# A change to a kernel

A Trainium2 kernel in Tile for eight cores. Each change is traced through the code before it is run; then its result is given, and at the end why.

## The inputs

From the reference program:

~~~python
D_MODEL = 1024
BATCH = 1
SEQ = 256
DEPTH = 2
CHUNK = 64
Q_BLOCK = 128
MEM_LEN = 256
BRANCH_W = D_MODEL // 2
HEAD_DIM = 64
D_RNN = BRANCH_W
RNN_BLOCKS = 8
RNN_BLOCK_W = D_RNN // RNN_BLOCKS
CONV_W = 4
RG_C = 8.0
DSA_HEADS = BRANCH_W // HEAD_DIM
DSA_LATENT = 128
IDX_HEADS = 8
IDX_DIM = 64
TOPK_MAX = 256
FOX_HEADS = BRANCH_W // HEAD_DIM
MEM_HEADS = 4
MEM_HEAD_DIM = 128
NUM_BUCKETS = 32
MAX_DISTANCE = 128
D_FF = 2816
N_BRANCH = 3
EPS = 1e-6
NEG = -1e30
IN_SPLITS = (D_RNN, D_RNN,
             DSA_HEADS * HEAD_DIM, DSA_LATENT, IDX_HEADS * IDX_DIM, IDX_DIM, IDX_HEADS,
             FOX_HEADS * HEAD_DIM, FOX_HEADS * HEAD_DIM, FOX_HEADS * HEAD_DIM, FOX_HEADS,
             D_MODEL, D_MODEL, D_MODEL)
D_IN = sum(IN_SPLITS)
kernel_name = 'hybrid_chunk_causal_rglru_dsa_fox_block'
~~~

The reference program's inputs, by name, type and shape, before any split over the cores:

~~~text
x: bfloat16 [1, 256, 1024]
mem: bfloat16 [1, 256, 1024]
ffn1_norm: bfloat16 [2, 1024]
ffn1_w_gu: bfloat16 [2, 1024, 5632]
ffn1_w_down: bfloat16 [2, 2816, 1024]
mix_norm: bfloat16 [2, 1024]
w_in: bfloat16 [2, 1024, 6864]
conv_w: bfloat16 [2, 4, 512]
conv_b: bfloat16 [2, 512]
rg_wa: bfloat16 [2, 8, 64, 64]
rg_ba: bfloat16 [2, 512]
rg_wx: bfloat16 [2, 8, 64, 64]
rg_bx: bfloat16 [2, 512]
rg_lambda: bfloat16 [2, 512]
kv_norm: bfloat16 [2, 128]
w_uk: bfloat16 [2, 8, 64, 128]
w_uv: bfloat16 [2, 8, 128, 64]
forget_bias: bfloat16 [2, 8]
w_branch: bfloat16 [2, 3, 512, 1024]
w_out: bfloat16 [2, 1024, 1024]
xattn_norm: bfloat16 [2, 1024]
mem_norm: bfloat16 [2, 1024]
w_mq: bfloat16 [2, 1024, 512]
w_mkv: bfloat16 [2, 1024, 1024]
w_mo: bfloat16 [2, 512, 1024]
ffn2_norm: bfloat16 [2, 1024]
ffn2_w_gu: bfloat16 [2, 1024, 5632]
ffn2_w_down: bfloat16 [2, 2816, 1024]
t5_bias: bfloat16 [32, 8]
final_norm: bfloat16 [1024]
~~~

## The kernel

This version passes the check below. Parts that the changes do not touch are left out, as marked.

~~~python
import numpy as np
import ml_dtypes
import concourse.bass as bass
from concourse import mybir
F32 = mybir.dt.float32
BF = mybir.dt.bfloat16
FH = mybir.dt.float16
ACT = mybir.ActivationFunctionType
ALU = mybir.AluOpType
AX = mybir.AxisListType
ALL = ("core_a", "core_b", "hbm")
GROUPS = [list(range(8))]
# ... lines 13 to 16 left out
SENT = -2e30
# ... lines 18 to 36 left out
def _bucket(rel):
# ... lines 38 to 42 left out
    for i, lo in enumerate((12, 16, 23, 32, 46, 64, 91)):
# ... lines 44 to 46 left out
C_ID, C_ONE, C_CM, C_I4, C_E, C_SEL, C_T5 = 0, 128, 256, 384, 416, 928, 944
C_REP = 944 + 512
C_END = C_REP + 128
def _consts():
# ... lines 51 to 54 left out
    c[:, C_CM:C_CM + 128] = np.where(s <= t, 0.0, NEG)
# ... lines 56 to 64 left out
    adm = np.zeros((8, 256), np.float32)
    hot = np.zeros((8, 8, 128), np.float32)
    for r in range(8):
        adm[r, 64 * (r // 2 + 1):] = NEG
        hot[r, r, :] = 1.0
    b = ml_dtypes.bfloat16
    return c.astype(b), adm.astype(b), hot.astype(b)
def kernel(tc, ins, outs):
    nc = tc.nc
    out = outs[0]
    G, T = nc.gpsimd, nc.tensor
# ... lines 76 to 93 left out
    V, S = InOrder(nc.vector), InOrder(nc.scalar)
# ... lines 95 to 97 left out
    d_hot = nc.inline_tensor(hot_np, name="k_hot")
    pid = nc.sync.partition_id()
# ... lines 100 to 106 left out
    with ExitStack() as es:
        cp = es.enter_context(tc.sbuf_pool(name="cp", bufs=1))
# ... lines 109 to 111 left out
        a1 = es.enter_context(tc.sbuf_pool(name="a1", bufs=1))
        ap = es.enter_context(tc.sbuf_pool(name="ap", bufs=2))
        dp = es.enter_context(tc.tile_pool(name="dp", bufs=1, space=bass.MemoryType.DRAM))
        pp = es.enter_context(tc.psum_pool(name="pp", bufs=7))
        pw = es.enter_context(tc.psum_pool(name="pw", bufs=1))
        def ps(shape, dt=F32):
            return pp.tile(shape, dt, name="ps", tag="ps")
# ... lines 119 to 124 left out
        def mm(o, l, r, start=True, stop=True, **kw):
            return on_pe(T.matmul(o, lhsT=l, rhs=r, start=start, stop=stop, **kw))
        def tr(o, i, idn):
            return on_pe(T.transpose(o, i, idn))
        def warm(n):
            if not n:
                return
            w = pw.tile([128, 512], F32, name="pw")
            for _ in range(n):
                m = T.matmul(w[:], lhsT=xt[:, 0, 0:128], rhs=xt[:, 0, 0:512], start=True, stop=True)
                on_pe(m)
        def ld(o, i, anchor=None, eng=None):
            d = (eng or nc.sync).dma_start(out=o, in_=i)
            gate(d, anchor)
            return d
        xt = cp.tile([128, 2, 1024], BF, name="xt", tag="xt")
        for a in range(2):
            ld(xt[:, a, :], ins["x"][0, 128 * a:128 * a + 128, :])
        gsa = cp.tile([16, 128], BF, name="gsa")
        ld(gsa[:], ins["ffn1_norm"][:, :].rearrange("l (k p) -> (l k) p", p=128), eng=nc.scalar)
        cb = cp.tile([128, C_CM], BF, name="cb")
        ld(cb[:], d_const[:, 0:C_CM], eng=nc.scalar)
        cb2 = cp.tile([128, 176], BF, name="cb2")
        ld(cb2[:, 0:160], d_const[:, C_CM:C_CM + 160], eng=G)
        ld(cb2[:, 160:176], d_const[:, C_SEL:C_SEL + 16], eng=G)
        cb3 = cp.tile([32, C_END - C_E], BF, name="cb3")
        ld(cb3[:], d_const[0:32, C_E:C_END], eng=G)
        C3 = lambda c0, c1: cb3[:, c0 - C_E:c1 - C_E]
        CC = lambda p0, p1, c0, c1: cb2[p0:p1, c0 - C_CM:c1 - C_CM]
        ident = cb[:, C_ID:C_ID + 128]
        ones = cb[:, C_ONE:C_ONE + 128]
        gst = cp.tile([72, 128], BF, name="gst")
        NORMS = ["mix_norm", "xattn_norm", "mem_norm", "ffn2_norm"]
        for i, n in enumerate(NORMS):
            ld(gst[16 * i:16 * i + 16, :], ins[n][:, :].rearrange("l (k p) -> (l k) p", p=128), eng=G)
        ld(gst[64:72, :], ins["final_norm"][:].rearrange("(k p) -> k p", p=128), eng=G)
        vst = cp.tile([16, 64], BF, name="vst")
        ld(vst[0:8, :], ins["conv_w"][:, :, :].rearrange("l j c -> (l j) c"), eng=G)
        for i, n in enumerate(["conv_b", "rg_ba", "rg_bx", "rg_lambda"]):
            ld(vst[8 + 2 * i:10 + 2 * i, :], ins[n][:, :], eng=G)
        wax = cp.tile([64, 2, 2, 64], BF, name="wax")
        ld(wax[:, :, 0, :], ins["rg_wa"][:, 0].rearrange("l c d -> c l d"), eng=G)
        ld(wax[:, :, 1, :], ins["rg_wx"][:, 0].rearrange("l c d -> c l d"), eng=G)
        wuk = cp.tile([64, 2, 128], BF, name="wuk")
        ld(wuk[:], ins["w_uk"][:, 0].rearrange("l d c -> d l c"), eng=G)
        wuv = cp.tile([128, 2, 64], BF, name="wuv")
        ld(wuv[:], ins["w_uv"][:, 0].rearrange("l c d -> c l d"), eng=G)
        fb = cp.tile([8, 2], BF, name="fb")
        ld(fb[:], ins["forget_bias"][:, :].rearrange("l h -> h l"), eng=G)
        kvr = cp.tile([2, 128], BF, name="kvr")
        ld(kvr[:], ins["kv_norm"][:, :], eng=G)
        t5c = cp.tile([32, 1], BF, name="t5c")
        ld(t5c[:], ins["t5_bias"][:, :], eng=G)
        kp = lambda a: a.rearrange("(k p) n -> p k n", p=128)
        def load_gu(which, l, anchor):
            gu = wf.tile([128, 8, 2, FS], BF, name="gu")
            src = ins[f"ffn{which}_w_gu"]
            for z in range(2):
                for kh in range(2):
                    v = src[l, kh * 512:(kh + 1) * 512, bass.ds(pid * FS + z * DFF, FS)]
# ... lines 185 to 202 left out
        def load_wx(l, anchor):
            wx = wp.tile([128, 8, 200], BF, name="wx")
            for z in (2, 0, 1):
                ld(wx[:, :, 64 * z:64 * z + 64], kp(w_in[l, :, bass.ds(pid * 64 + O_XR + 512 * z, 64)]), anchor)
                if z == 2:
                    ld(wx[:, :, 192:200], kp(w_in[l, :, O_F:O_F + 8]), anchor)
            return wx
        def load_wc(l, anchor):
            wc = wp.tile([128, 8, 320], BF, name="wc")
            ld(wc[:, :, 192:320], kp(w_in[l, :, O_CKV:O_CKV + 128]), anchor)
            for z in range(3):
                ld(wc[:, :, 64 * z:64 * z + 64], kp(w_in[l, :, bass.ds(pid * 64 + O_QC + 512 * z, 64)]), anchor)
            return wc
        def load_gates(l, anchor):
            wg = wp.tile([128, 8, 3, 128], BF, name="wg")
            for z in range(3):
                ld(wg[:, :, z, :], kp(w_in[l, :, bass.ds(pid * 128 + O_G + 1024 * z, 128)]), anchor)
            return wg
        def load_out(l, anchor):
            wb0 = wp.tile([128, 8, 128], BF, name="wb0")
            wb1 = wp.tile([64, 8, 128], BF, name="wb1")
            wb = [wb0[64:128], wb1[:], wb0[0:64]]
            for z, b in enumerate((2, 1, 0)):
                ld(wb[z], ins["w_branch"][l, b].rearrange("(r p) n -> p r n", p=64), anchor)
            wo = wp.tile([128, 1024], BF, name="wo")
            ld(wo[:], ins["w_out"][l], anchor)
            return wb, wo
        def load_mq(l, a0, a1_):
            mq = wp.tile([128, 8, 512], BF, name="mq", tag="mq")
            for h, a in enumerate((a0, a1_)):
                ld(mq[:, 4 * h:4 * h + 4], kp(ins["w_mq"][l, 512 * h:512 * h + 512]), a)
            return mq
        def load_mo(l, anchor):
            mo = wp.tile([128, 4, 1024], BF, name="mo")
            for h in range(2):
                ld(mo[:, 2 * h:2 * h + 2], kp(ins["w_mo"][l, 256 * h:256 * h + 256]), anchor)
            return mo
        xo = cp.tile([32, 1024], BF, name="xo")
        ld(xo[:], ins["x"][0, bass.ds(pid * 32, 32), :])
        ffn1_w = (load_gu(1, 0, None), load_dn(1, 0, None))
        mt = cp.tile([128, 2, 1024], BF, name="mt")
        ld(mt[:], ins["mem"][0].rearrange("(a p) d -> p a d", p=128))
        w1a = wp.tile([128, 8, 136], BF, name="w1")
        ld(w1a[:, :, 64:136], kp(w_in[0, :, O_KI:O_KI + 72]))
# ... lines 247 to 254 stand in the diff
        S.preload_act_table_set("natural_log_exp_and_others")
        idf = cp.tile([128, 128], FH, name="idf")
        def table(name, anchor):
            i = S.preload_act_table_set(name)
            after(i, anchor)
            return i
        LN, TANH = "natural_log_exp_and_others", "exp_and_others"
        def rsqrt(o, i, inv):
            n = o.shape[0]
            S.activation(o, i, ACT.Ln, scale=inv, bias=epsc[0:n])
            return S.activation(o, o, ACT.Exp, scale=-0.5)
        def rsqrt_newton(o, i, inv):
            n = list(o.shape)
            t = ap.tile(n, F32, name="nwt")
            u = ap.tile(n, F32, name="nwu")
            I = mybir.dt.int32
            V.tensor_scalar(t[:], i, inv, EPS, ALU.mult, ALU.add)
            V.tensor_scalar(o.bitcast(I), t[:].bitcast(I), -0.5, float(0x5f3759df), ALU.mult, ALU.add)
            for _ in range(3):
                V.tensor_tensor(u[:], o, o, ALU.mult)
                V.scalar_tensor_tensor(u[:], u[:], -0.5, t[:], ALU.mult, ALU.mult)
                V.scalar_tensor_tensor(o, u[:], 1.5, o, ALU.add, ALU.mult)
        def transposed(src, n, name):
            p = ps([128, n], BF)
            tr(p[:], src[:], ident[0:n, 0:n])
            g = cp.tile([128, n], F32, name=name)
            V.tensor_copy(g[:], p[:])
            return g
        gT = {}
        def gain(name, l):
            if name == "ffn1_norm":
                return gTa[:, 8 * l:8 * l + 8]
            if "g" not in gT:
                gT["g"] = transposed(gst, 72, "gTb")
            i = 64 if name == "final" else NORMS.index(name) * 16 + l * 8
            return gT["g"][:, i:i + 8]
# ... lines 291 to 294 left out
        def rows_T(xn, cols):
            tp = ps([128, 8, 128], FH)
            for k in range(8):
                tr(tp[:, k, :], xn[:, cols(k)], idf[:])
            return tp
        warm(2)
# ... lines 301 to 304 left out
        for a in range(2):
            V.tensor_tensor_reduce(junk[0][:, 0:512].bitcast(BF), xt[:, a, 0:512], xt[:, a, 0:512], 1.0, 0.0,
                                   ALU.mult, ALU.add, accum_out=ssh[:, 0, a:a + 1])
            S.activation(junk[1][:, 0:512].bitcast(BF), xt[:, a, 512:1024], ACT.Square, accum_out=ssh[:, 1, a:a + 1])
            if a == 0:
                V.tensor_copy(idf[:], ident)
        V.tensor_tensor(ss0[:], ssh[:, 0], ssh[:, 1], ALU.add)
        gTa = transposed(gsa, 16, "gTa")
        warm(3)
# ... lines 314 to 317 left out
        for a in range(2):
            tp = [ps([128, 4, 128], FH) for _ in range(2)]
            for k in range(8):
                tr(tp[k // 4][:, k % 4, :], xns[a][:, 128 * k:128 * k + 128], idf[:])
            src = [t[:].rearrange("p k (r t) -> p k r t", r=4) for t in tp]
            dst = [h0[i][:, 4 * a:4 * a + 4, :].rearrange("p r (k t) -> p k r t", k=4) for i in range(2)]
            V.tensor_tensor(dst[0], src[0], g[:, 0:4, None, None].broadcast_to([128, 4, 4, 32]), ALU.mult)
            for k in range(4):
                e0 = S.activation(dst[1][:, k], src[1][:, k], ACT.Copy, scale=g[:, 4 + k:5 + k])
        table(TANH, e0)
        warm(1)
        rep = cp.tile([32, 128], F32, name="rep")
        V.tensor_copy(rep[:], C3(C_REP, C_REP + 128))
        h_all = h0
        def own_rows():
            xsh = xp.tile([128, 256], F32, name="xsh")
            tpo = ps([128, 8, 32], BF)
            for k in range(8):
                tr(tpo[:, k, :], xo[:, 128 * k:128 * k + 128], ident[0:32, 0:32])
# ... lines 337 to 343 left out
        REPEAT, SPLIT = {"repeat": "R p f -> S p R f"}, {"rearrange": "R p (S f) -> S p R f"}
        def exchange2(moves):
            with tc.collective(replica_groups=GROUPS, shared_outs=[m[0] for m in moves], sems=len(moves)) as cc:
                ns = [cc.remote_dma_broadcast_einops(o, i, remote_sem=r, **how)
                      for (o, i, how), r in zip(moves, cc.sems)]
                for (o, _, _), r, n in zip(moves, cc.sems, ns):
                    cc.wait_inc(r, n, acquire=[o])
        def gather_h(hown):
            o = [ap.tile([128, 8, 128], FH, name=f"hall{i}") for i in range(2)]
            exchange2([(o[i][:], hown[:, 128 * i:128 * i + 128], REPEAT) for i in range(2)])
# ... lines 354 to 360 left out
        def add_reduced(recv, scale, x_old):
            xn = xp.tile([128, 256], F32, name="xsh")
            first = None
            for i in range(2):
                c = slice(128 * i, 128 * i + 128)
                p = ps([128, 128])
                for s in range(8):
                    m = mm(p[:], ident, recv[i][:, s, :], s == 0, s == 7)
                    first = first or m
                V.scalar_tensor_tensor(xn[:, c], p[:], scale, x_old[:, c], ALU.mult, ALU.add)
# ... lines 371 to 373 left out
        def norm_own(x, g, odt=FH, split=False, tanh_next=False, w2=7, fill=None):
            sq = ap.tile([128, 256], BF, name="sq")
            xg = a1.tile([128, 8, 32], F32, name="xg")
            for i in range(2):
                c = slice(128 * i, 128 * i + 128)
                S.activation(sq[:, c], x[:, c], ACT.Square)
                V.tensor_tensor(xg[:, 4 * i:4 * i + 4], x[:, c].rearrange("p (k t) -> p k t", k=4),
                                g[:, 4 * i:4 * i + 4, None].broadcast_to([128, 4, 32]), ALU.mult)
            warm(2)
            p = ps([128, 32])
            for k in range(8):
                mm(p[:], ones, sq[:, 32 * k:32 * k + 32], k == 0, k == 7)
# ... lines 386 to 388 left out
            warm(w2)
            e = rsqrt(r[:], p[:], 1.0)
            if tanh_next:
                table(TANH, e)
            rb = r[:, None, :].broadcast_to([128, 8, 32])
            if split:
                hl = a1.tile([128, 2, 8, 32], FH, name="hl")
                nrm[0] = V.tensor_tensor(hl[:, 0], xg[:], rb, ALU.mult)
                V.tensor_tensor(xg[:], xg[:], rb, ALU.mult)
                V.tensor_tensor(hl[:, 1], xg[:], hl[:, 0], ALU.subtract)
                return hl[:, 0].rearrange("p k t -> p (k t)"), hl
            h = a1.tile([128, 256], odt, name="hown" if odt == FH else "hfin")
            for i in range(2):
                nrm[0] = V.tensor_tensor(h[:, 128 * i:128 * i + 128].rearrange("p (k t) -> p k t", k=4), xg[:, 4 * i:4 * i + 4],
                                         rb[:, 4 * i:4 * i + 4], ALU.mult)
            return h
        def send_partials(lhs_fn, nk, rhs_list, ln_next, wait=4, more=None):
            snd = [a1.tile([128, 8, 4, 32], FH, name=f"snd{i}") for i in range(2)]
            for mp in range(4):
                pz = [ps([128, 256]) for _ in range(2)]
                for ks in ((range(nk - 1)), (nk - 1,)):
                    for z in range(2):
                        for k in ks:
                            mm(pz[z][:], lhs_fn(k, 2 * mp + z), rhs_list[k], k == 0, k == nk - 1)
                for z in range(2):
                    src = pz[z][:].rearrange("p (s t) -> p s t", s=8)
                    dst = snd[mp // 2][:, :, 2 * (mp % 2) + z, :]
                    if z:
                        sent[0] = S.copy(dst, src)
# ... lines 418 to 420 left out
            if wait:
                warm(wait)
            if ln_next:
                sent[1] = table(LN, sent[0])
            o = [a1.tile([128, 8, 128], FH, name=f"rcv{i}") for i in range(2)]
            exchange2([(o[i][:], snd[i][:].rearrange("p s m t -> p (s m t)"), SPLIT) for i in range(2)]
                      + ([(*extra, REPEAT)] if extra else []))
            return o
        def ffn(h, w, wait=4, mid=None):
# ... lines 430 to 433 left out
            acc = [[ps([128, 256]) for _ in range(2)] for _ in chunks]
            def gm(c, z, k):
                n = chunks[c]
                return mm(acc[c][z][0:n, :], gu[:, k, z, 128 * c:128 * c + n], hk(h, k), k == 0, k == 7)
            for kh in range(2):
                for c in range(3):
                    for k in range(4 * kh, 4 * kh + 4):
                        m = gm(c, 0, k)
                        anchor = anchor or m
            ts = []
            for c, n in enumerate(chunks):
                t = a1.tile([128, 256], F32, name=f"fft{c}")
                S.activation(t[0:n], acc[c][0][0:n, :], ACT.Tanh, scale=0.5)
                V.scalar_tensor_tensor(t[0:n], t[0:n], 1.0, acc[c][0][0:n, :], ALU.add, ALU.mult)
                ts.append(t)
            if mid:
                mid()
            for c, n in enumerate(chunks):
                for k in range(8):
                    gm(c, 1, k)
                a = ap.tile([128, 256], FH, name=f"ffa{c}")
                V.tensor_tensor(a[0:n], ts[c][0:n], acc[c][1][0:n, :], ALU.mult)
                acts.append(a[0:n, :])
            lens = (128, 128, 96)
            rcv = send_partials(lambda k, m: dn[0:lens[k], k, 128 * m:128 * m + 128], 3, acts, True, wait)
            return rcv, anchor
        prm = {}
        def params():
            vps = ps([64, 16], BF)
            tr(vps[:], vst[:], ident[0:16, 0:16])
            vT = cp.tile([64, 16], F32, name="vT")
            V.tensor_copy(vT[:], vps[:])
            diag = cp.tile([64, 8, 64], BF, name="diag")
            for j in range(8):
                G.tensor_scalar(diag[:, j, :], ident[0:64, 0:64], vT[:, j:j + 1], None, ALU.mult)
# ... lines 469 to 484 stand in the diff
            G.memset(bsb[:, 511:512], 0.0)
            S.copy(bsb[:, 0:511], bps[:, 0:511])
            bdr = dp.tile([128, 512], BF, name="bdr")
            nc.sync.dma_start(out=bdr[:], in_=bsb[:])
            tb = cp.tile([128, 256], BF, name="tb")
# ... lines 490 to 498 stand in the diff
        mem = {}
        def mem_rows():
            mem["ss"] = ap.tile([128, 2], F32, name="mss")
            for a in range(2):
                junk = a1.tile([128, 1024], FH, name=f"xn{a}")
                S.activation(junk[:].bitcast(BF), mt[:, a, :], ACT.Square, accum_out=mem["ss"][:, a:a + 1])
        def mem_rr():
            rr = ap.tile([128, 2], F32, name="mrr")
            rsqrt(rr[:], mem["ss"][:], 1.0 / 1024)
            mem["rr"] = rr
        def mem_T():
            xn = [rows_scaled(mt, mem["rr"][:, a:a + 1], a, f"xn{a}") for a in range(2)]
            mem["tp"] = [rows_T(xn[a], lambda k: slice(k, 1024, 8)) for a in range(2)]
        def mem_evac():
            mT = cp.tile([128, 8, 256], FH, name="mT")
            for a in range(2):
                S.copy(mT[:, :, 128 * a:128 * a + 128], mem["tp"][a][:])
            mem["T"] = mT
        def mem_w(l, anchor):
            mgn = a1.tile([128, 8], BF, name="mgn")
            ld(mgn[:], ins["mem_norm"][l].rearrange("(p k) -> p k", k=8), anchor)
            t = wp.tile([128, 8, 128], BF, name="mkw")
            ld(t[:], ins["w_mkv"][l].rearrange("(p k) n -> p k n", k=8), anchor)
            mem["w"] = t, mgn
        def mem_gain(anchor):
            t, g = mem["w"]
            u = wp.tile([128, 8, 128], FH, name="mkg")
            after(G.tensor_tensor(u[:], t[:], g[:, :, None].broadcast_to([128, 8, 128]), ALU.mult), anchor)
            mem["u"] = u
        def mem_kv():
            p = ps([128, 256])
            for k in range(8):
                mm(p[:], mem["u"][:, k, :], mem["T"][:, k, :], k == 0, k == 7)
            kvs = wp.tile([128, 256], FH, name="kvs")
            win["kvs"] = S.copy(kvs[:], p[:])
            kva = wp.tile([128, 8, 256], FH, name="kva")
            mem["a"] = kva
            return kva[:], kvs[:]
        def mem_vT():
            kva = mem["a"]
            tps = []
            for a in range(2):
                tp = ps([128, 4, 128], FH)
                for h in range(4):
                    tr(tp[:, h, :], kva[:, 4 + h, 128 * a:128 * a + 128], idf[:])
                tps.append(tp)
            return wp.tile([128, 2, 4, 128], FH, name="vm"), tps
        def mix_front(l, hl, w, wx):
            w1, wq = w
            flat = lambda k: hl[:, :, k, :]
            p = ps([128, 2, 32])
            for k in range(8):
                mm(p[:], w1[:, k, 0:128], flat(k), k == 0, k == 7)
            ko = a1.tile([128, 32], F32, name="ko")
            V.tensor_copy(ko[:], p[:, 0, :])
            win["ko"] = V.tensor_tensor(ko[:], p[:, 1, :], ko[:], ALU.add)
            ho = [ap.tile([128, 8, 128], FH, name=f"hall{i}") for i in range(2)]
            ki = a1.tile([128, 8, 32], F32, name="kia")
            hf = hl[:, 0].rearrange("p k t -> p (k t)")
            exchange2([(ho[i][:], hf[:, 128 * i:128 * i + 128], REPEAT) for i in range(2)] + [(ki[:], ko[:], REPEAT)])
            pwt = ps([32, 8])
            for k in range(8):
                for z in range(2):
                    mm(pwt[:], hl[:, z, k, :], w1[:, k, 128:136], k + z == 0, k + z == 8)
            wi = a1.tile([32, 8], F32, name="wi")
            V.tensor_scalar(wi[:], pwt[:], 0.125 * 8 ** -0.5, None, ALU.mult)
            p = ps([128, 4, 2, 32])
            p4 = ps([128, 8])
            for j in range(4):
                for k in range(8):
                    mm(p[:, j], wq[:, k, 128 * j:128 * j + 128], flat(k), k == 0, k == 7)
                if j == 1:
                    mm(p4[:], rep[:], wi[:])
            wsel = a1.tile([128, 2], F32, name="wsel")
            wtmp = [a1.tile([128, 8], F32, name=f"wtmp{g}") for g in range(2)]
            wbd = a1.tile([128, 2, 32], F32, name="wbd")
            for g in range(2):
                V.tensor_tensor(wtmp[g][:], p4[:], cb2[:, 160 + 8 * g:168 + 8 * g], ALU.mult)
            for g in range(2):
                V.reduce_sum(wsel[:, g:g + 1], wtmp[g][:], axis=AX.X)
            qi = a1.tile([128, 4, 32], F32, name="qi")
            V.tensor_copy(qi[:], p[:, :, 0, :])
            V.tensor_tensor(qi[:], p[:, :, 1, :], qi[:], ALU.add)
            for g in range(2):
                win["wbd"] = V.tensor_scalar(wbd[:, g, :], CC(0, 128, C_I4, C_I4 + 32), wsel[:, g:g + 1], None, ALU.mult)
            anchor = None
            rl = a1.tile([128, 2, 256], F32, name="rl")
            for g in range(2):
                pd = ps([128, 256])
                m = mm(pd[:], qi[64 * g:64 * g + 64].rearrange("p j t -> p (j t)"),
                       ki[64 * g:64 * g + 64].rearrange("p r t -> p (r t)"))
                anchor = anchor or m
                if g:
                    V.tensor_scalar(rl[:, g, :], pd[:], 0.0, None, ALU.max)
                else:
                    S.activation(rl[:, g, :], pd[:], ACT.Relu)
            win["dots_"] = anchor
# ... lines 596 to 610 stand in the diff
                mm(p[0:m, :], lhs_fn(k), hk(h, k), k == 0, k == 7)
# ... lines 612 to 692 stand in the diff
                V.tensor_reduce(mx[:], p[:, 0:n], axis=AX.X, op=ALU.max, negate=True)
                return mx
            def soft_exp(p, n, mx, name):
                pr = ap.tile([128, 256], FH, name="pr", tag=f"pr{n}")
                sm = a1.tile([128, 1], F32, name=f"sm{name}")
                S.activation(pr[:, 0:n], p[:, 0:n], ACT.Exp, bias=mx[:], accum_out=sm[:])
                return pr, sm
            def soft_div(ps_, n):
                pr, sm = ps_
                V.reciprocal(sm[:], sm[:])
                V.tensor_scalar(pr[:, 0:n], pr[:, 0:n], sm[:], None, ALU.mult)
            def soft_T(ps_, n):
                tp = ps([128, 2, 128], FH)
                for b in range(n // 128):
                    tr(tp[:, b, :], ps_[0][:, 128 * b:128 * b + 128], idf[:])
                return tp
            def soft_copy(tp, n, name):
                pt = a1.tile([128, 2, 128], FH, name=name)
                V.tensor_copy(pt[:, 0:n // 128, :], tp[:, 0:n // 128, :])
                return pt
            def attend(vals, pts):
                p = ps([64, 256])
                mm(p[:, 0:128], vals[0], pts[0][:, 0, :])
# ... lines 716 to 804 stand in the diff
                t.append(a1.tile([128, 256], FH, name=f"mg{i}"))
                V.scalar_tensor_tensor(t[i][:], tg[:, b, :], 1.0, p[:], ALU.add, ALU.mult)
                if i:
                    V.tensor_tensor(t[i][:], t[i - 1][:], t[i][:], ALU.add)
            warm(2)
            mg = t[2]
            return send_partials(lambda k, m: wo[:, 128 * m:128 * m + 128], 1, [mg[:]], True, 0, mem_kv)
        def xattn(l, x, w):
            mq, mo = w
            h = norm_own(x, gain("xattn_norm", l), w2=3)
            p = ps([128, 4, 32])
            for hd in range(4):
                for k in range(8):
                    mm(p[:, hd, :], mq[:, k, 128 * hd:128 * hd + 128], h[:, 32 * k:32 * k + 32], k == 0, k == 7)
            warm(1)
            q = ap.tile([128, 4, 32], FH, name="xq")
            win["xq"] = V.tensor_scalar(q[:], p[:], 128 ** -0.5, None, ALU.mult)
            p = ps([128, 256])
            for hd in range(4):
                mm(p[32 * hd:32 * hd + 32, :], q[:, hd, :], mem["a"][:, hd, :], tile_position=(0, 32 * hd))
            vm, tps = mem_vT()
            mx = ap.tile([128, 1], F32, name="mx")
            V.tensor_reduce(mx[:], p[:], axis=AX.X, op=ALU.max, negate=True)
            pr = ap.tile([128, 256], FH, name="pr")
            sm = ap.tile([128, 1], F32, name="sm")
            S.activation(pr[:], p[:], ACT.Exp, bias=mx[:], accum_out=sm[:])
            for b in range(2):
                S.copy(vm[:, b], tps[b][:])
            warm(2)
            V.reciprocal(sm[:], sm[:])
            V.tensor_scalar(pr[:], pr[:], sm[:], None, ALU.mult)
            tp = ps([128, 2, 128], FH)
            for b in range(2):
                tr(tp[:, b, :], pr[:, 128 * b:128 * b + 128], idf[:])
            warm(1)
            pt = ap.tile([128, 2, 128], FH, name="xpt")
            V.tensor_copy(pt[:], tp[:])
            p = ps([128, 4, 32])
            for hd in range(4):
                for b in range(2):
                    mm(p[:, hd, :], vm[:, b, hd, :], pt[:, b, 32 * hd:32 * hd + 32], b == 0, b == 1)
            o = ap.tile([128, 4, 32], FH, name="xo_")
            V.tensor_copy(o[:], p[:])
            warm(1)
            xn = xp.tile([128, 256], F32, name="xsh")
            for i in range(2):
                c = slice(128 * i, 128 * i + 128)
                p = ps([128, 4, 32])
                for m in range(4):
                    for hd in range(4):
                        mm(p[:, m, :], mo[:, hd, 128 * (4 * i + m):128 * (4 * i + m) + 128], o[:, hd, :], hd == 0, hd == 3)
                V.tensor_tensor(xn[:, c], p[:].rearrange("p m t -> p (m t)"), x[:, c], ALU.add)
            return xn
        win = {}
        for l in range(2):
# ... lines 860 to 874 left out
            h_all, psc, xg = mix_front(l, hl, idx_w, wxn)
            if l == 0:
                params_end()
            if l == 0:
                qkv_w = load_wc(0, win["ko"]), wxn
                mem_w(0, win["ko"])
                g_w = load_gates(l, win["ko"])
            else:
                g_w = load_gates(l, win["dots_"])
                mq = load_mq(l, win["dots_"], win["dots_"])
            st = mixer(l, h_all, psc, xg, qkv_w + (g_w,))
            if l == 0:
                o_w = load_out(0, win["mk"])
            rcv = merge(*st, o_w)
            if l == 0:
                mq = load_mq(l, win["of"], win["of"])
            mo = load_mo(l, win["kvs"])
            gu2 = load_gu(2, l, win["kvs"])
            dn2 = load_dn(2, l, win["kvs"])
# ... lines 894 to 908 left out
        tp = ps([128, 256])
        for q in range(4):
            for j in range(2):
                k = 2 * q + j
                mm(tp[32 * q:32 * q + 32, 128 * j:128 * j + 128], y[:, 32 * k:32 * k + 32], idf[:], tile_position=(0, 32 * q))
# ... lines 914 to 921 left out
~~~

## The check

Each version is built for the chip and then run in the instruction-level simulator with its race detector on. The run must end, and the outputs must be finite and agree with the reference within bounds. A version can fail by a data race, a semaphore race, a deadlock, NaN or inf, wrong values, a read of memory that it has not written, or a refusal by the build. The simulator fills memory that was never written with NaN and refuses most reads of bytes that still belong to an earlier tile. Tile gives a tile its slot at its first write; tiles of one tag take their slots in the order in which the code first writes them, while other ready work may be reordered; a deadlock over slots is found when the kernel is built. The race detector takes semaphore waits and drains, with what follows from them, as order. Queue order serves between TensorE's matmuls and transposes, except in the row-tile case below; on another engine it does not order a compute instruction's write after an earlier compute instruction's read, whatever the distance. It also counts as data races, when nothing orders them, two engines on one PSUM bank and 32-partition quadrant, reads included; two matmuls from different row tiles of one tiling mode into one bank and quadrant; and two Pool instructions in which different Q7 cores both read or both write the same 16 partitions, the cores being counted from each operand's start partition. A wait on an engine's compute instruction covers its earlier compute instructions. Most reads of SBUF or PSUM bytes last written under another tensor's name are refused, padding included.

## Change 1, to the kernel above

~~~diff
--- before.py
+++ after.py
@@ -247,8 +247,9 @@
         wxn = load_wx(0, None)
         adm = cp.tile([32, 256], BF, name="adm")
         ld(adm[:], d_adm[bass.ds(pid, 1), :].broadcast_to([32, 256]))
-        hot = cp.tile([8, 128], BF, name="hot")
-        ld(hot[:], d_hot[bass.ds(pid, 1), :, :].rearrange("a h t -> (a h) t"))
+        hot = cp.tile([72, 128], BF, name="hot")
+        for i in (0, 64):
+            ld(hot[i:i + 8, :], d_hot[bass.ds(pid, 1), :, :].rearrange("a h t -> (a h) t"))
         G.tensor_copy(w1a[:, :, 0:64], w1a[:, :, 64:128])
         epsc = cp.tile([128, 1], F32, name="epsc")
         V.memset(epsc[:], EPS)
@@ -469,16 +470,12 @@
             hb = cp.tile([64, 4], F32, name="hb")
             V.tensor_scalar(hb[:], vT[:, 10:14], 0.5, None, ALU.mult)
             k1 = cp.tile([64, 2], F32, name="k1")
-            on = cp.tile([8, 256], F32, name="on")
-            G.memset(on[:], 1.0)
             ab = cp.tile([64, 2], F32, name="ab")
             V.scalar_tensor_tensor(ab[:], vT[:, 14:16], -1.0, vT[:, 14:16], ALU.mult, ALU.max)
             S.activation(ab[:], ab[:], ACT.Exp, scale=-1.0)
             S.activation(ab[:], ab[:], ACT.Ln, bias=1.0)
             V.tensor_scalar(k1[:], vT[:, 14:16], -1.0, 0.0, ALU.mult, ALU.max)
             prm["ab"] = ab
-            fbf = cp.tile([8, 2], F32, name="fbf")
-            V.tensor_copy(fbf[:], fb[:])
             bps = ps([128, 512])
             mm(bps[:, 0:511], t5c[:, 0:1].broadcast_to([32, 128]), C3(C_T5, C_T5 + 511))
             bsb = cp.tile([128, 512], BF, name="bsb")
@@ -490,9 +487,15 @@
             bflat = bdr[:].rearrange("a b -> (a b)")
             nc.sync.dma_start(out=tb[:], in_=bflat[127:127 + 128 * 511].rearrange("(t j) -> t j", j=511)[:, 0:256])
             kvT = transposed(kvr, 2, "kvT")
-            nhot = cp.tile([8, 128], F32, name="nhot")
-            G.tensor_scalar(nhot[:], hot[:], -1.0, None, ALU.mult)
-            prm.update(wax=wax, wuk=wuk, wuv=wuv, vT=vT, diag=diag, hb=hb, k1=k1, fbf=fbf, tb=tb, kvT=kvT, nhot=nhot, on=on)
+            fps = ps([128, 2])
+            mm(fps[:], hot[0:8, :], fb[:])
+            fbb = cp.tile([128, 2, 2], F32, name="fbb")
+            V.tensor_copy(fbb[:, 0], fps[:])
+            V.tensor_scalar(fbb[:, 1], fps[:], -1.0, None, ALU.mult)
+            tri = cp.tile([128, 256], F32, name="tri")
+            V.scalar_tensor_tensor(tri[:, 0:128], CC(0, 128, C_CM, C_CM + 128), -1.0, ident, ALU.is_lt, ALU.add)
+            G.memset(tri[:, 128:256], 1.0)
+            prm.update(wax=wax, wuk=wuk, wuv=wuv, vT=vT, diag=diag, hb=hb, k1=k1, fbb=fbb, tb=tb, kvT=kvT, tri=tri)
         def params_end():
             V.tensor_tensor(prm["k1"][:], prm["k1"][:], prm["ab"][:], ALU.add)
             V.tensor_scalar(prm["k1"][:], prm["k1"][:], -4.0, None, ALU.mult)
@@ -596,15 +599,14 @@
             wxr = lambda k: wx[:, k, 0:128]
             px = block(ho, wxr, 128, None, range(3))
             psc = ps([32, 256])
+            mm(psc[:], ident[0:32, 0:32], adm[:], True, False)
             for g in range(2):
-                mm(psc[:], wbd[:, g, :], rl[:, g, :], g == 0, g == 1)
+                mm(psc[:], wbd[:, g, :], rl[:, g, :], False, g == 1)
             block(ho, wxr, 128, px, range(3, 8))
-            xpad = a1.tile([64, 260], FH, name="xpad")
+            xpad = a1.tile([128, 260], FH, name="xpad")
             G.memset(xpad[:, 0:4], 0.0)
-            S.copy(xpad[:, 4:260], px[0:64, :])
-            gr = a1.tile([64, 256], F32, name="gr")
-            S.copy(gr[:], px[64:128, :])
-            return ho, psc, (xpad, gr)
+            S.copy(xpad[:, 4:260], px[:])
+            return ho, psc, xpad
         def block(h, lhs_fn, m, p=None, ks=range(8)):
             p = p or ps([128, 256])
             for k in ks:
@@ -612,81 +614,108 @@
             return p
         def mixer(l, h, psc, xg, w):
             wc, wx, wg = w
-            xpad, gr = xg
+            xpad, gr = xg[0:64], xg[64:128, 4:260]
             wk = a1.tile([32, 256], F32, name="wk")
-            V.tensor_tensor(wk[:], psc[:], adm[:], ALU.add)
             m8 = a1.tile([32, 8], F32, name="m8")
+            cur = psc
             for _ in range(8):
-                V.max(m8[:], wk[:])
-                V.match_replace(wk[:], m8[:], wk[:], SENT)
+                V.max(m8[:], cur[:])
+                V.match_replace(wk[:], m8[:], cur[:], SENT)
+                cur = wk
             mk = a1.tile([32, 256], BF, name="mk")
             win["mk"] = V.tensor_scalar(mk[:], wk[:], -1.5e30, NEG, ALU.is_gt, ALU.mult)
-            g2 = a1.tile([64, 256], F32, name="g2")
-            G.tensor_tensor(g2[:], gr[:], gr[:], ALU.mult)
-            G.tensor_scalar(g2[:], g2[:], 0.044715, 1.0, ALU.mult, ALU.add)
-            G.tensor_tensor(g2[:], g2[:], gr[:], ALU.mult)
-            pf = block(h, lambda k: wx[:, k, 128:200], 72)
-            z = a1.tile([8, 256], F32, name="fz")
-            S.activation(z[:], pf[64:72, :], ACT.Identity, bias=prm["fbf"][:, l:l + 1])
-            qb = a1.tile([64, 256], FH, name="qb")
-            S.activation(qb[:], pf[0:64, :], ACT.Copy, scale=0.125)
-            pcv = ps([64, 256])
-            for j in range(4):
-                mm(pcv[:], prm["diag"][:, 4 * l + j, :], xpad[:, 1 + j:257 + j], j == 0, j == 3)
-            xc = a1.tile([64, 256], FH, name="xc")
-            S.activation(xc[:], pcv[:], ACT.Identity, bias=prm["vT"][:, 8 + l:9 + l])
-            e = a1.tile([8, 256], F32, name="fe")
-            G.tensor_scalar(e[:], z[:], 0.0, 2.0, ALU.min, ALU.mult)
-            G.tensor_tensor(e[:], e[:], z[:], ALU.subtract)
-            G.tensor_scalar(z[:], z[:], 0.0, None, ALU.min)
+            g2f = a1.tile([128, 256], F32, name="g2")
+            g2 = g2f[64:128, :]
+            G.tensor_tensor(g2, gr, gr, ALU.mult)
+            G.tensor_scalar(g2, g2, 0.044715, 1.0, ALU.mult, ALU.add)
+            G.tensor_tensor(g2, g2, gr, ALU.mult)
             pc = block(h, lambda k: wc[:, k, 192:320], 128)
             csq = a1.tile([128, 256], BF, name="csq")
             S.activation(csq[:], pc[:], ACT.Square)
             craw = a1.tile([128, 256], F32, name="m0")
             S.activation(craw[:], pc[:], ACT.Copy, scale=prm["kvT"][:, l:l + 1])
-            pql = ps([128, 256])
-            mm(pql[:], prm["wuk"][:, l, :], qb[:])
-            ql = a1.tile([128, 256], FH, name="ql")
-            pr_ = ps([64, 2, 256])
-            for zz in range(2):
-                mm(pr_[:, zz, :], prm["wax"][:, l, zz, :], xc[:])
+            pf = block(h, lambda k: wx[:, k, 128:200], 72)
+            qz = a1.tile([72, 256], FH, name="qz")
+            S.activation(qz[:], pf[0:72, :], ACT.Copy, scale=0.125)
             pm = ps([128, 256])
             mm(pm[:], ones, csq[:])
             cr = a1.tile([128, 256], F32, name="m2")
             S.activation(cr[:], pm[:], ACT.Ln, scale=8.0, bias=epsc[:])
+            pcv = ps([64, 256])
+            for j in range(4):
+                mm(pcv[:], prm["diag"][:, 4 * l + j, :], xpad[:, 1 + j:257 + j], j == 0, j == 3)
             S.activation(cr[:], cr[:], ACT.Exp, scale=-0.5)
             cT = a1.tile([128, 256], FH, name="cT")
-            S.activation(e[:], e[:], ACT.Exp)
-            S.activation(e[:], e[:], ACT.Ln, bias=1.0)
             G.tensor_tensor(cT[:], craw[:], cr[:], ALU.mult)
-            G.tensor_tensor(e[:], z[:], e[:], ALU.subtract)
+            xc = a1.tile([64, 256], FH, name="xc")
+            S.activation(xc[:], pcv[:], ACT.Identity, bias=prm["vT"][:, 8 + l:9 + l])
+            zt = ps([128, 2])
+            for a in range(2):
+                mm(zt[:, a:a + 1], qz[64:72, 128 * a:128 * a + 128], hot[64:72, 0:1])
+            fa = a1.tile([128, 2], F32, name="fa")
+            fr = a1.tile([128, 2], F32, name="fr")
+            S.activation(fa[:], zt[:], ACT.Abs, scale=8.0, bias=prm["fbb"][:, 0, l:l + 1])
+            S.activation(fr[:], zt[:], ACT.Relu, scale=-8.0, bias=prm["fbb"][:, 1, l:l + 1])
+            pql = ps([128, 256])
+            mm(pql[:], prm["wuk"][:, l, :], qz[0:64, :])
+            pr_ = ps([64, 2, 256])
+            for zz in range(2):
+                mm(pr_[:, zz, :], prm["wax"][:, l, zz, :], xc[:])
+            S.activation(fa[:], fa[:], ACT.Exp, scale=-1.0)
+            S.activation(fa[:], fa[:], ACT.Ln, bias=1.0)
+            mem_gain(G.tensor_tensor(fa[:], fa[:], fr[:], ALU.add))
+            ql = a1.tile([128, 256], FH, name="ql")
             S.copy(ql[:], pql[:])
+            pqk = block(h, lambda k: wc[:, k, 0:128], 128)
+            qc = a1.tile([64, 256], FH, name="qc")
+            S.activation(qc[:], pqk[0:64, :], ACT.Copy, scale=0.125)
+            kc = a1.tile([64, 256], FH, name="kc")
+            S.copy(kc[:], pqk[64:128, :])
             S.preload_act_table_set(TANH)
-            pqk = block(h, lambda k: wc[:, k, 0:128], 128)
+            pv = block(h, lambda k: wc[:, k, 128:192], 64)
+            pvb = ps([128, 2, 64])
+            for a in range(2):
+                mm(pvb[:, a, :], cT[:, 128 * a:128 * a + 128], prm["wuv"][:, l, :])
+            plf = []
+            tri = prm["tri"]
+            def fox_logits(a, n):
+                p = ps([128, 256])
+                mm(p[:, 0:n], qc[:, 128 * a:128 * a + 128], kc[:, 0:n], True, False)
+                mm(p[:, n - 128:n], ident, CC(0, 128, C_CM, C_CM + 128), False, False)
+                for b in range(a + 1):
+                    mm(p[:, 128 * b:n], fa[:, b:b + 1].broadcast_to([128, 128]), tri[:, 0:n - 128 * b], False, b == a)
+                plf.append(p)
+            fox_logits(0, 128)
+            fox_logits(1, 256)
             rgt = a1.tile([64, 2, 256], F32, name="rgt")
             k1 = prm["k1"]
             for zz in range(2):
                 S.activation(rgt[:, zz, :], pr_[:, zz, :], ACT.Tanh, scale=0.5, bias=prm["hb"][:, 2 * zz + l:2 * zz + l + 1])
             th = a1.tile([64, 256], F32, name="th")
             S.activation(th[:], rgt[:, 0, :], ACT.Tanh, scale=k1[:, l:l + 1], bias=k1[:, l:l + 1])
-            G.tensor_scalar(th[:], th[:], -1e-18, None, ALU.min)
-            S.activation(g2[:], g2[:], ACT.Tanh, scale=0.7978845608028654)
+            vT_ = a1.tile([64, 256], FH, name="vT_")
+            S.copy(vT_[:], pv[0:64, :])
+            at = a1.tile([64, 256], F32, name="at")
+            S.activation(at[:], rgt[:, 0, :], ACT.Exp, scale=k1[:, l:l + 1], bias=k1[:, l:l + 1])
+            S.activation(g2, g2, ACT.Tanh, scale=0.7978845608028654)
+            dn_ = a1.tile([64, 256], F32, name="dnm")
             iu = a1.tile([64, 256], F32, name="iu")
+            gg = a1.tile([64, 256], F32, name="gg")
+            G.tensor_tensor(dn_[:], at[:], at[:], ALU.mult)
             G.tensor_scalar(iu[:], rgt[:, 1, :], 1.0, None, ALU.add)
             G.tensor_tensor(iu[:], iu[:], xc[:], ALU.mult)
-            G.tensor_scalar(g2[:], g2[:], 1.0, None, ALU.add)
-            g2f = G.tensor_tensor(g2[:], g2[:], gr[:], ALU.mult)
-            pv = block(h, lambda k: wc[:, k, 128:192], 64)
-            pvb = ps([128, 2, 64])
-            for a in range(2):
-                mm(pvb[:, a, :], cT[:, 128 * a:128 * a + 128], prm["wuv"][:, l, :])
+            G.tensor_scalar(g2, g2, 1.0, None, ALU.add)
+            G.tensor_tensor(gg[:], g2, gr, ALU.mult)
             tg = a1.tile([128, 3, 256], F32, name="tg")
             def gate_block(b):
-                p = block(h, lambda k: wg[:, k, b, :], 128)
-                return lambda: S.activation(tg[:, b, :], p[:], ACT.Tanh, scale=0.5)
-            gate_block(1)()
-            gate_block(2)()
-            S.preload_act_table_set(LN)
+                p = ps([128, 256])
+                part = lambda ks: block(h, lambda k: wg[:, k, b, :], 128, p, ks)
+                return part, lambda: S.activation(tg[:, b, :], p[:], ACT.Tanh, scale=0.5)
+            part2, tanh2 = gate_block(2)
+            part2(range(8))
+            tpv = ps([128, 2, 64], FH)
+            for a in range(2):
+                tr(tpv[:, a, :], vT_[:, 128 * a:128 * a + 128], idf[0:64, 0:64])
             mka = gather(mk[:], "mka", 32)
             def soft_max(p, n, name):
                 mx = a1.tile([128, 1], F32, name=f"mx{name}")
@@ -716,89 +745,67 @@
                 mm(p[:, 128:256], vals[0], pts[1][:, 0, :], True, False)
                 mm(p[:, 128:256], vals[1], pts[1][:, 1, :], False, True)
                 return p
-            qc = a1.tile([64, 256], FH, name="qc")
-            V.tensor_scalar(qc[:], pqk[0:64, :], 0.125, None, ALU.mult)
-            kc = a1.tile([64, 256], FH, name="kc")
-            V.tensor_copy(kc[:], pqk[64:128, :])
-            vb = a1.tile([128, 2, 64], FH, name="vb")
-            V.tensor_copy(vb[:], pvb[:])
-            cu = a1.tile([8, 256], F32, name="fcu")
-            V.tensor_tensor_scan(cu[:], prm["on"][:], e[:], 0.0, ALU.mult, ALU.add)
-            vT_ = a1.tile([64, 256], FH, name="vT_")
-            V.tensor_copy(vT_[:], pv[0:64, :])
             pld = []
             for a, n in ((0, 128), (1, 256)):
                 p = ps([128, 256])
                 mm(p[:, 0:n], ql[:, 128 * a:128 * a + 128], cT[:, 0:n], True, False)
                 mm(p[:, 0:n], ident, prm["tb"][:, 256 - n:256], False, False)
                 pld.append(p)
+            mxf = [soft_max(plf[a], n, f"f{a}") for a, n in ((0, 128), (1, 256))]
+            ef0 = soft_exp(plf[0], 128, mxf[0], "f0")
+            ef1 = soft_exp(plf[1], 256, mxf[1], "f1")
+            vc = a1.tile([128, 2, 64], FH, name="vc")
+            S.copy(vc[:], tpv[:])
+            tanh2()
+            soft_div(ef0, 128)
+            soft_div(ef1, 256)
+            V.scalar_tensor_tensor(th[:], dn_[:], 1.0, th[:], ALU.add, ALU.mult)
+            G.tensor_scalar(th[:], th[:], -0.25, 0.5, ALU.mult, ALU.pow)
+            vb = a1.tile([128, 2, 64], FH, name="vb")
+            V.tensor_copy(vb[:], pvb[:])
             for a, n in ((0, 128), (1, 256)):
                 for j in range(4):
                     m = mm(pld[a][:, 0:n], C3(C_E + 128 * j, C_E + 128 * j + 128), mka[:, 4 * a + j, 0:n], False, j == 3)
             win["dsa"] = m
-            plf = []
-            def fox_logits(a, n):
-                p = ps([128, 256])
-                mm(p[:, 0:n], qc[:, 128 * a:128 * a + 128], kc[:, 0:n], True, False)
-                mm(p[:, n - 128:n], ident, CC(0, 128, C_CM, C_CM + 128), False, False)
-                mm(p[:, 0:n], prm["nhot"][:], cu[:, 0:n], False, True)
-                plf.append(p)
-            fox_logits(0, 128)
-            fox_logits(1, 256)
             mxd = [soft_max(pld[a], n, f"d{a}") for a, n in ((0, 128), (1, 256))]
+            tp0 = soft_T(ef0, 128)
+            tp1 = soft_T(ef1, 256)
+            tf0 = soft_copy(tp0, 128, "pt2")
+            tf1 = soft_copy(tp1, 256, "pt3")
             ed0 = soft_exp(pld[0], 128, mxd[0], "d0")
             ed1 = soft_exp(pld[1], 256, mxd[1], "d1")
-            dn_ = a1.tile([64, 256], F32, name="dnm")
-            S.activation(dn_[:], th[:], ACT.Ln, scale=-1.0, bias=1.0)
-            S.activation(th[:], th[:], ACT.Ln, scale=-0.5)
-            mem_gain(G.tensor_tensor(th[:], th[:], dn_[:], ALU.subtract))
+            part0, tanh0 = gate_block(0)
+            part0(range(4))
+            p = attend([vc[:, 0, :], vc[:, 1, :]], (tf0, tf1))
+            of = a1.tile([128, 256], FH, name="of")
+            win["of"] = S.copy(of[64:128, :], p[:])
+            V.tensor_tensor(iu[:], iu[:], th[:], ALU.mult)
             soft_div(ed0, 128)
-            mxf0 = soft_max(plf[0], 128, "f0")
             soft_div(ed1, 256)
-            mxf1 = soft_max(plf[1], 256, "f1")
+            part0(range(4, 8))
+            hr = a1.tile([64, 256], F32, name="hr")
+            V.tensor_tensor_scan(hr[:], at[:], iu[:], 0.0, ALU.mult, ALU.add)
             tp0 = soft_T(ed0, 128)
             tp1 = soft_T(ed1, 256)
             td0 = soft_copy(tp0, 128, "pt0")
             td1 = soft_copy(tp1, 256, "pt1")
-            ef0 = soft_exp(plf[0], 128, mxf0, "f0")
-            ef1 = soft_exp(plf[1], 256, mxf1, "f1")
-            S.activation(th[:], th[:], ACT.Exp, scale=0.5)
-            tpv = ps([128, 2, 64], FH)
-            for a in range(2):
-                tr(tpv[:, a, :], vT_[:, 128 * a:128 * a + 128], idf[0:64, 0:64])
+            tanh0()
+            part1, tanh1 = gate_block(1)
+            part1(range(4))
             p = attend([vb[:, 0, :], vb[:, 1, :]], (td0, td1))
-            gate0 = gate_block(0)
+            V.scalar_tensor_tensor(of[0:64, :], hr[:], 0.5, gg[:], ALU.mult, ALU.mult)
             od = a1.tile([64, 256], FH, name="od")
             win["od"] = S.copy(od[:], p[:])
-            soft_div(ef0, 128)
-            soft_div(ef1, 256)
-            vc = a1.tile([128, 2, 64], FH, name="vc")
-            S.copy(vc[:], tpv[:])
-            at = a1.tile([64, 256], F32, name="at")
-            S.activation(at[:], rgt[:, 0, :], ACT.Exp, scale=k1[:, l:l + 1], bias=k1[:, l:l + 1])
-            tp0 = soft_T(ef0, 128)
-            tp1 = soft_T(ef1, 256)
-            V.tensor_tensor(iu[:], iu[:], th[:], ALU.mult)
-            tf0 = soft_copy(tp0, 128, "pt2")
-            tf1 = soft_copy(tp1, 256, "pt3")
-            hr = a1.tile([64, 256], F32, name="hr")
-            V.tensor_tensor_scan(hr[:], at[:], iu[:], 0.0, ALU.mult, ALU.add)
-            warm(1)
-            p = attend([vc[:, 0, :], vc[:, 1, :]], (tf0, tf1))
-            of = a1.tile([128, 256], FH, name="of")
-            S.copy(of[64:128, :], p[:])
-            win["of"] = V.scalar_tensor_tensor(of[0:64, :], hr[:], 0.5, g2[:], ALU.mult, ALU.mult)
-            S.preload_act_table_set(TANH)
-            gate0()
-            warm(1)
+            part1(range(4, 8))
+            tanh1()
             ofa = a1.tile([128, 8, 256], FH, name="ofa")
             oda = a1.tile([64, 8, 256], FH, name="oda")
-            exchange2([(oda[:], od[:], REPEAT), (ofa[64:128], of[64:128, :], REPEAT), (ofa[0:64], of[0:64, :], REPEAT)])
+            exchange2([(ofa[64:128], of[64:128, :], REPEAT), (ofa[0:64], of[0:64, :], REPEAT), (oda[:], od[:], REPEAT)])
             return tg, (ofa[0:64], oda[:], ofa[64:128])
         def merge(tg, o3, w):
             wb, wo = w
             t = []
-            for i, b in enumerate((1, 2, 0)):
+            for i, b in enumerate((2, 0, 1)):
                 p = ps([128, 256])
                 for r in range(8):
                     mm(p[:], wb[2 - b][:, r, :], o3[b][:, r, :], r == 0, r == 7)
~~~

### Trace

1. The diff, in order.
 - `hot` grows from [8,128] to [72,128], with DMAs to rows 0-7 and 64-71.
 - `params`: `on`, `fbf` and `nhot` go. `fps` (one "ps" bank), `fbb` [128,2,2] and `tri` [128,256] come.
 - `mix_front`: `psc` gets an `adm` matmul first. `xpad` becomes [128,260] and holds all of `px`; `gr` is no longer a tile.
 - `mixer`, first half: top-k starts on `psc`. `g2` lives on partitions 64-127 and `gg` is new. `qz`, `zt`, `fa` and `fr` replace `z`, `e`, `qb`. The fox logits use `tri`.
 - `mixer`, second half: fox runs before DSA. A Pool `pow` replaces Ln/Exp. Gates are split in parts and the exchange order changes.
 - `merge`: order (2, 0, 1).

2. `hot` and `fps`. Reads are `hot[0:8, :]`, `hot[64:72, 0:1]`, both written by DMA; rows 8-63 are never read. `hot[r, r, :] = 1.0`, so `mm(fps[:], hot[0:8, :], fb[:])` gives fb[r,l] on all 128 partitions, and `fbb` holds it with both signs. This closes.

3. `tri`. `np.where(s <= t, 0.0, NEG)` has query t on rows, as `mm(p[:, n - 128:n], ident, CC(...))` uses it. (CM < -1) + ident is 1 where s ≥ row. With lhsT `fa[:, b:b+1]` broadcast, out[t,s] = Σ_{k≤s} fa[k]. For a=0: b=0, columns 0-127. For a=1: b=0 covers 0-255, its second half all ones; b=1 covers 128-255 with tri[:,0:128]. `fa` = ln(1+exp(-|z|)) + relu(-z) = -log sigmoid(z), so the sum equals the old `-cu`. Both operands are F32. This closes.

4. `zt`. lhsT `qz[64:72, ...]` and rhs `hot[64:72, 0:1]` both start at partition 64, K=8, N=1. Fp16 against bf16 already occurs in `mm(pvb..., cT, wuv)`. `scale=8.0` undoes the 0.125 and Relu uses -8 with -fb. The second column's start clears bits, not data, as the Trainium skill's PSUM page states. This closes.

5. `psc`. `ident[0:32,0:32]` times `adm` writes 0 or NEG, and the two wbd matmuls accumulate. -1e30 plus a small score stays -1e30, as in the former addition. In the first trip `V.max` and `match_replace` read `psc`; later trips read `wk`, written in full by the first. This closes.

6. Recurrence. Let L = k1(t+1) ≤ 0, a = exp L. `dn_` = a²; (a²+1)·tanh L = a²-1; times -0.25, power 0.5: √(1-a²)/2. The former Ln/Exp path gave the same. At L = 0 it yields 0, without a log. Exp and Tanh both belong to `exp_and_others`, so the late `at` needs no further table. Values close. The Trainium skill does not say whether Pool takes `pow`.

7. PSUM slots, seven under "ps", in code order. At `fox_logits(1, 256)`: pr_, pv, pvb, plf0, plf1 = 5. `rgt` and `vT_` free two; gate 2 makes 4, `tpv` 5, pld0 and pld1 make 7. Then the exps, `vc`, `tanh2` and `vb` free five before `soft_T` takes two more. Never eight. `gather` is left out, so its use of "ps" cannot be counted. SBUF shrinks: `fz`, `fe`, `fcu`, `on`, `nhot` leave, while `tri` and `gg` balance `on` and `gr`.

8. Exchange, merge. The three moves keep their source and destination pairs; `of[64:128]` is written by ScalarE and `of[0:64]` by VectorE before it. `tg[:, b]` is indexed by b and `t[i]` by position, so the order (2, 0, 1) only changes the sum order. `vc` and `vb` are written before `attend`. `pr128`/`pr256` have two buffers and two uses each per layer. This closes.

9. Pool operands at partition 64. `gr = xg[64:128, 4:260]`, `g2 = g2f[64:128, :]`, so `G.tensor_tensor(g2, g2, gr, ALU.mult)` starts at 64. Counting cores from the operand's start, core 0 reads and writes partitions 64-79, core 3 reaches 112-127. Every visible Pool compute operand before the change starts at 0. Does any 128-partition Pool instruction sit near without a wait? `G.tensor_tensor(cT[:], craw[:], cr[:], ALU.mult)` starts at 0 with 128 partitions: core 4 reads and writes 64-79. Different cores read and write the same 16 partitions, the case the check names.

10. Is that pair ordered? `cT` waits on `craw` and `cr`, both ScalarE. ScalarE's earlier work is the xpad copy, `csq`, `craw`, `qz`, Ln and Exp; none reads `g2`. `g2`'s first cross-engine reader is `S.activation(g2, g2, ACT.Tanh, ...)`, much later. TensorE's `pcv` reads `xpad`, not `g2`. No chain leads from the third g2 instruction to `cT`, and the two share no bytes, so a tracker of RAW/WAR/WAW has nothing to wait for. The GPSIMD page of the Trainium skill says consecutive Pool instructions are no barrier between Q7 cores: a core starts its next share while others still work. So the queue gives no order.

11. More pairs of that kind. `G.memset(xpad[:, 0:4], 0.0)` writes partitions 64-79 by core 4, and the first g2 product writes them by core 0. That product waits on the ScalarE copy of columns 4-259, which shares no bytes with columns 0-3. `mem_gain`'s 128-partition product against `G.tensor_scalar(g2, g2, 1.0, ...)` is again such a pair: the two share no bytes, and the product's first reader is `mem_kv`, in merge.

12. The remaining start-64 access: `G.tensor_tensor(gg[:], g2, gr, ALU.mult)` reads at 64 and writes at 0. Its neighbours `iu` and `dn_` cover 0-63 with cores 0-3, and `gg` writes 0-63 with the same cores; `g2` is read by the core that wrote it. No conflict among these.

13. Weighing. Arithmetic, shapes, counted slots and tables close. What remains is the Pool hazard of steps 9-11: start-64 operands beside full-width Pool work that shares no bytes with them. The first candidate is the xpad memset against the first g2 product, then g2 against `cT`, in layer 0. It would be harmless only if the rule needs shared bytes or if the builder adds a wait for such pairs; neither is shown. The forecast is a data race, with moderate confidence.

Verdict before the run: it fails with a data race (chance of passing: 43 in 100).

### Result

The version was refused by the build.

~~~text
AssertionError: tensor_scalar on nc.gpsimd: op0=mult and op1=pow must each be one of bypass, add, subtract, mult, max, min, is_equal, is_gt, is_ge, is_le, is_lt, the Pool engine's TENSOR_SCALAR op set (neuron-cc: NCC_IXCG966 "Instruction engine check failed (Pool)"; a bit-vector op pair is a Vector-engine-only form there, NCC_IBIR766). not_equal and the bit-vector ops run on nc.vector.tensor_scalar; divide, pow, mod and abs_max on neither engine's tensor_scalar
~~~

## Trying a fix

The message rejects `op0=mult` with `op1=pow` on `nc.gpsimd`. The only such line is the change's `G.tensor_scalar(th[:], th[:], -0.25, 0.5, ALU.mult, ALU.pow)`. It also excludes `pow` on VectorE's `tensor_scalar`, so another engine name is no cure. The repair must supply 0.5·√(1-a²) from `th` = a²-1. ScalarE gives it as exp(0.5·ln(-0.25·th)). A Pool `min` with -1e-18 keeps the logarithm finite at zero, and `LN` and then `TANH` are loaded around the pair. No other printed line uses `pow`. Steps 9 to 11 name a second, independent risk: Pool work on `g2` at partition 64 beside full-width `cT`, `xpad` and `mem_gain` work maps partitions 64-79 to cores 0 and 4. Its five instructions go to VectorE, which keeps the layout.

~~~diff
--- before.py
+++ after.py
@@ -627,7 +627,7 @@
             g2f = a1.tile([128, 256], F32, name="g2")
             g2 = g2f[64:128, :]
-            G.tensor_tensor(g2, gr, gr, ALU.mult)
-            G.tensor_scalar(g2, g2, 0.044715, 1.0, ALU.mult, ALU.add)
-            G.tensor_tensor(g2, g2, gr, ALU.mult)
+            V.tensor_tensor(g2, gr, gr, ALU.mult)
+            V.tensor_scalar(g2, g2, 0.044715, 1.0, ALU.mult, ALU.add)
+            V.tensor_tensor(g2, g2, gr, ALU.mult)
             pc = block(h, lambda k: wc[:, k, 192:320], 128)
             csq = a1.tile([128, 256], BF, name="csq")
@@ -705,6 +705,6 @@
             G.tensor_scalar(iu[:], rgt[:, 1, :], 1.0, None, ALU.add)
             G.tensor_tensor(iu[:], iu[:], xc[:], ALU.mult)
-            G.tensor_scalar(g2, g2, 1.0, None, ALU.add)
-            G.tensor_tensor(gg[:], g2, gr, ALU.mult)
+            V.tensor_scalar(g2, g2, 1.0, None, ALU.add)
+            V.tensor_tensor(gg[:], g2, gr, ALU.mult)
             tg = a1.tile([128, 3, 256], F32, name="tg")
             def gate_block(b):
@@ -761,5 +761,9 @@
             soft_div(ef1, 256)
             V.scalar_tensor_tensor(th[:], dn_[:], 1.0, th[:], ALU.add, ALU.mult)
-            G.tensor_scalar(th[:], th[:], -0.25, 0.5, ALU.mult, ALU.pow)
+            G.tensor_scalar(th[:], th[:], -1e-18, None, ALU.min)
+            S.preload_act_table_set(LN)
+            S.activation(th[:], th[:], ACT.Ln, scale=-0.25)
+            S.activation(th[:], th[:], ACT.Exp, scale=0.5)
+            S.preload_act_table_set(TANH)
             vb = a1.tile([128, 2, 64], FH, name="vb")
             V.tensor_copy(vb[:], pvb[:])
~~~

The refused operation is gone, and Ln and Exp give the same value without a new tile. The clamped input is at least 2.5e-19, so its logarithm is finite. `TANH` is back before the later Exp and Tanh. No visible Pool compute operand starts at 64 any more. VectorE's new instructions wait only for earlier work, and the PSUM count stays at seven. Left-out code and the new matmuls, which the refusal kept from running, remain the risk. Chance of passing: 72 in 100.

The patched version passed the check.

The run confirms that Ln and Exp on ScalarE replace the refused `pow` with right values; it was not run on a chip. The patch cures the fault. It gives up the Pool square root and brings back a switch to `LN` and one to `TANH` in each layer. The five `g2` and `gg` instructions moved to VectorE answer no message: that hunk was not tested alone, so no need for it is proven.

## Why change 1 failed

The deciding rule comes from the message: each ALU op of a Pool `tensor_scalar` must be in that instruction's op set on that engine. It looks at the instruction form alone, so operands, shapes and order play no part. Before the change the square root was taken by ScalarE's Ln and Exp, and Pool's `tensor_scalar` on `th` had only a `min`, which the set holds.

On a chip. The build refuses this version, so no program exists and nothing reaches a chip.

The trace in hindsight. Step 6 met the deciding line and left open whether Pool takes `pow`. Step 13 then counted the arithmetic as closed and dropped the question. The printed code gave the warning: every other Pool `tensor_scalar` uses only mult, add or min, and this is the only `pow` anywhere in it. A new operation on an engine is a question of refusal, which comes before any race.

Steps 9 to 11 forecast a race from Pool operands starting at 64. The first result shows no race, since the build refused the version before any run. The patched version moves that work to VectorE, so its pass does not bear the forecast out either. Steps 10 and 11 infer that nothing orders the pairs from dependencies on shared bytes alone; neither message shows such a race.

Step 6's algebra does hold for the line as written, with `th` as a²-1, -0.25 times it under a square root gives √(1-a²)/2. The patched version reaches that value by another route, up to rounding, except where `th` is above -1e-18: there its clamp gives about 5e-10, where the refused line would give 0 at `th` = 0.

To carry over. When a change moves arithmetic to a Pool `tensor_scalar`, check each ALU op against the set which that instruction takes on that engine, before tracing values or order. An op that no other line of the kernel gives to that instruction stays an open risk of refusal until a rule closes it.
